# A change to a kernel

A Trainium2 kernel in raw Bass. Each change is traced through the code before it is run; then its result is given, and at the end why.

## The inputs

From the reference program:

~~~python
D_MODEL = 2048
BATCH = 1
SEQ = 256
DEPTH = 2
MEM_LEN = 256
N_MIXERS = 2
HEAD_DIM = 128
MIX_WIDTH = D_MODEL
CROSS_HEADS = 4
CROSS_WIDTH = CROSS_HEADS * HEAD_DIM
TOK_WIDTH = MIX_WIDTH - CROSS_WIDTH
CONV_WIDTH = 3
DIFF_HEAD_DIM = 64
DIFF_HEADS = TOK_WIDTH // (2 * DIFF_HEAD_DIM)
IN_WIDTH = 3 * TOK_WIDTH + CROSS_WIDTH + MIX_WIDTH
ROPE_THETA = 10000.0
RMS_EPS = 1e-6
Q_BLOCK = 128
NEG_BIG = -1e30
N_CONV_LAYERS = (DEPTH + 1) // 2
N_DIFF_LAYERS = DEPTH // 2
kernel_name = "hybrid_shortconv_diffattn_memxattn"
_drawn_inputs = setup_inputs
def setup_inputs(seed: int = 0) -> dict:
    key = jax.random.key(seed)
    ks = jax.random.split(key, 14)
    f32 = jnp.float32
    x = jax.random.normal(ks[0], (BATCH, SEQ, D_MODEL), f32)
    mem = jax.random.normal(ks[1], (BATCH, MEM_LEN, D_MODEL), f32)
    offsets = jax.random.randint(ks[2], (BATCH, 1), 0, 1024, dtype=jnp.int32)
    positions = offsets + jnp.arange(SEQ, dtype=jnp.int32)[None, :]
    pre_norm = 1.0 + 0.05 * jax.random.normal(ks[3], (DEPTH, D_MODEL), f32)
    post_norm = 1.0 + 0.05 * jax.random.normal(ks[4], (DEPTH, D_MODEL), f32)
    mem_norm = 1.0 + 0.05 * jax.random.normal(ks[5], (DEPTH, D_MODEL), f32)
    w_in = jax.random.normal(ks[6], (DEPTH, D_MODEL, IN_WIDTH), f32) * D_MODEL ** -0.5
    w_kv_mem = jax.random.normal(ks[7], (DEPTH, D_MODEL, 2 * CROSS_WIDTH), f32) * D_MODEL ** -0.5
    w_out = jax.random.normal(ks[8], (DEPTH, MIX_WIDTH, D_MODEL), f32) * MIX_WIDTH ** -0.5
    conv_w = jax.random.normal(ks[9], (N_CONV_LAYERS, TOK_WIDTH, CONV_WIDTH), f32) * CONV_WIDTH ** -0.5
    diff_lambda = 0.1 * jax.random.normal(ks[10], (N_DIFF_LAYERS, 4, DIFF_HEAD_DIM), f32)
    diff_subln = 1.0 + 0.05 * jax.random.normal(ks[11], (N_DIFF_LAYERS, 2 * DIFF_HEAD_DIM), f32)
    return {"x": x, "mem": mem, "positions": positions, "pre_norm": pre_norm,
            "post_norm": post_norm, "mem_norm": mem_norm, "w_in": w_in,
            "w_kv_mem": w_kv_mem, "w_out": w_out, "conv_w": conv_w,
            "diff_lambda": diff_lambda, "diff_subln": diff_subln}
def setup_inputs(seed=0):
    import zlib
    import numpy as np
    out = dict(_drawn_inputs(seed))
    spreads = {}
    factors = {'mem_norm': 8.0, 'diff_lambda': 4.473, 'diff_subln': 8.0}
    for name, (base, spread) in spreads.items():
        noise = np.random.default_rng([zlib.crc32(name.encode()), seed]).standard_normal(out[name].shape)
        drawn = base * np.exp(spread * noise) if base else spread * noise
        out[name] = __import__('jax').numpy.asarray(drawn.astype(out[name].dtype))
    for name, factor in factors.items():
        out[name] = (out[name] * factor).astype(out[name].dtype)
    return out
~~~

## The kernel

This version passes the check below. Parts that the changes do not touch are left out, as marked.

~~~python
import math
import numpy as np
import concourse.bass as bass
from concourse import mybir
D_MODEL, SEQ, MEM_LEN, DEPTH = 2048, 256, 256, 2
HEAD_DIM, CROSS_HEADS, DIFF_DIM, CONV_WIDTH = 128, 4, 64, 3
CROSS_WIDTH = CROSS_HEADS * HEAD_DIM
TOK_WIDTH = D_MODEL - CROSS_WIDTH
ROPE_THETA, RMS_EPS, NEG_BIG = 10000.0, 1e-6, -1e30
P = 128
KT = D_MODEL // P
TT = SEQ // P
BCOLS = 256
ACOLS = 512
UNIT = 1024
SLOTS = 4
B_UNITS = KT * BCOLS // UNIT
A_UNITS = KT * ACOLS // UNIT
B_KT = KT // B_UNITS
A_KT = KT // A_UNITS
PAIRS = TOK_WIDTH // BCOLS
QM_COL = 3 * TOK_WIDTH
GATE_COL = QM_COL + CROSS_WIDTH
XGATE_COL = GATE_COL + TOK_WIDTH
OUT_ORDER = [0, 2, 4, 6, 8, 12, 14, 10]
STORES = [(0, 0, 1024), (0, 1024, 2048)] + [(1, ACOLS * g, ACOLS * (g + 1)) for g in range(4)]
LAMBDA_INIT = 0.8 - 0.6 * math.exp(-0.3 * 1)
TWO_PI = (6.28125, 2029 / 2 ** 20, 2 * math.pi - 6.28125 - 2029 / 2 ** 20)
ROUND = 1.5 * 2.0 ** 23
PI_BELOW = 3.1415925
# ... lines 31 to 34 left out
G_MIX, U_MIX = 7, 32
# ... lines 36 to 39 left out
G_V, U_V = 40, 184
G_PAIR, U_PAIR = 43, 208
G_XG1, U_XG1 = 61, 280
G_OUT1, U_OUT1 = 63, 288
UNITS = U_OUT1 + 4 * A_UNITS
STEPS = KT // 2
N_MEM0, N_X, N_MEM1, N_H1 = 0, STEPS, 2 * STEPS, 3 * STEPS
def columns_before(G, row_groups):
    return G - row_groups
class Steps:
    def __init__(self, eng, sem, base=0):
        self.eng, self.sem, self.base, self.n = eng, sem, base, 0
    def did(self, ins):
        ins.then_inc(self.sem, 1)
        self.n += 1
    def need(self):
        if isinstance(self.base, int) and self.base + self.n == 0:
            return
        self.eng.wait_ge(self.sem, self.base + self.n)
def build(nc, x_in, mem_in, positions, pre_norm, post_norm, mem_norm, w_in, w_kv_mem, w_out,
          conv_w, diff_lambda, diff_subln, rope_consts, out):
    f32, f32r, i32 = mybir.dt.float32, mybir.dt.float32r, mybir.dt.int32
    ALU, ACT, AX = mybir.AluOpType, mybir.ActivationFunctionType, mybir.AxisListType.X
    def sb(name, shape, dt=f32):
        return nc.alloc_sbuf_tensor(name, shape, dt).ap()
    XA = sb("hT_split", [P, KT, 2 * SEQ], f32r)
    XC = sb("branchT_split", [P, KT, 2 * SEQ], f32r)
    xb_at = -(-nc.sbuf_base // 32) * 32
    XB = sb("memT_split", [P, KT, 2 * MEM_LEN], f32r)
    L1 = nc.alloc_sbuf_tensor_at("layer1_area", [P, KT * 2 * MEM_LEN], f32, offset=xb_at).ap()
    xres = sb("x_residual", [P, TT, D_MODEL])
    S = sb("stage_area", [P, 2 * D_MODEL])
    raw = sb("raw_ring", [P, SLOTS, UNIT])
    whi = sb("hi_ring", [P, SLOTS, UNIT], f32r)
    wlo = sb("lo_ring", [P, SLOTS, UNIT], f32r)
    kmT = sb("kmT", [P, CROSS_HEADS, MEM_LEN])
    vm = sb("vm", [P, MEM_LEN // P, CROSS_WIDTH])
    qmT = sb("qmT", [P, CROSS_HEADS, SEQ])
    area = sb("layer0_area", [P, D_MODEL + 4])
    small = sb("small_terms", [P, 2, 256])
    xgate = sb("cross_gate0", [P, CROSS_HEADS, SEQ])
    ident = sb("ident", [P, P])
    mask = sb("causal_mask", [P, P])
    cosT = sb("cosT", [P, SEQ])
    sinT = sb("sinT", [P, SEQ])
    mem_rstd_row = sb("mem_rstd_row", [P, MEM_LEN])
    gT = sb("normT", [P, 2 * DEPTH * KT])
    convw = sb("convw", [P, 2 * PAIRS * CONV_WIDTH])
    cols = sb("columns", [P, 96])
    mem_raw = S.rearrange("p (t d) -> p t d", t=TT)
    y_all = S.rearrange("p (t d) -> p t d", t=TT)
    V = S[:, 0:TT * TOK_WIDTH].rearrange("p (t d) -> p t d", t=TT)
# ... lines 92 to 96 left out
    def l1(at):
        return L1[:, at:at + 512]
# ... lines 99 to 125 left out
    subg_raw, o_eps = cols[:, 80:81], cols[:, 82:86]
    ps = nc.alloc_psum_tensor("psum", [P, 8, 512], f32).ap()
    def banks(s):
        return ps[:, 2 * s:2 * s + 2, :]
    score = ps[:, 4:8, :].rearrange("p (m b) c -> p m b c", b=2)
    score1 = score[:, :, 0, :].rearrange("p m (h k) -> p m h k", h=2)
    score0 = score[:, :, 1, 0:256].rearrange("p m (h k) -> p m h k", h=2)
    def sem(name):
        return nc.alloc_semaphore(name)
    raw_loaded = [sem(f"raw_loaded{i}") for i in range(SLOTS)]
    hi_ready, lo_ready = sem("hi_ready"), sem("lo_ready")
    unit_done, half_done = sem("unit_done"), sem("half_done")
    small_copied = sem("small_copied")
    bank_free = sem("bank_free")
    mem_loaded = [sem(f"mem_loaded{i}") for i in range(4)]
    x_loaded, rows_loaded, misc_loaded = sem("x_loaded"), sem("rows_loaded"), sem("misc_loaded")
    gpost_loaded, rot_loaded, out_stored = sem("gpost_loaded"), sem("rot_loaded"), sem("out_stored")
    late_loaded = sem("positions_lambda_loaded")
    mem_squared, x_squared, x_new = sem("mem_squared"), sem("x_squared"), sem("x_new")
    y_squared, y_taken = sem("y_squared"), sem("y_taken")
    ident_step, const_ready = sem("ident_step"), sem("const_ready")
    tr_done, tr_hi, tr_lo = sem("tr_done"), sem("tr_hi"), sem("tr_lo")
    norm_turned, norm_ready = sem("norm_turned"), sem("norm_ready")
    diag_ready, row_done, row_copied = sem("diag_ready"), sem("row_done"), sem("row_copied")
    xs_ready = sem("xs_ready")
    angle_ready, table_ready = sem("angle_ready"), sem("table_ready")
    km_ready = sem("km_ready")
    xs_done, xmax_ready, xexp_done, xprob_ready = (sem("xscore_done"), sem("xmax_ready"),
                                                   sem("xexp_done"), sem("xprob_ready"))
    xt_done, xpt_ready, xo_done, xo_taken = sem("xturn_done"), sem("xprobT_ready"), sem("xout_done"), sem("xout_taken")
    tanh_done, branch_ready = sem("tanh_done"), sem("branch_ready")
    rope_done, s_done, max_ready, exp_done = sem("rope_done"), sem("score_done"), sem("max_ready"), sem("exp_done")
    w_ready, wt_done, wt_ready = sem("weights_ready"), sem("weights_turned"), sem("weightsT_ready")
    pv_done, o_copied, on_ready, n_done, o_taken = sem("pv_done"), sem("o_copied"), sem("o_normed"), sem("o_turned"), sem("o_taken")
    out_ready = sem("out_ready")
    dve_step = sem("dve_step")
    X_SCALE, D_SCALE = HEAD_DIM ** -0.5, DIFF_DIM ** -0.5
    block_cm = nc.Block()
    block = block_cm.__enter__()
    @block.sync
    def _(sp):
        def unit(u, slot, dst, src):
            if not isinstance(u, int) or u >= SLOTS:
                sp.wait_ge(lo_ready, u - SLOTS + 1)
            sp.dma_start(dst, src).then_inc(raw_loaded[slot], 16)
        def column_group(u, w, col, at={}):
            w = w.rearrange("(k p) n -> p k n", p=P)
            for n in range(B_UNITS):
                if n in at:
                    at[n]()
                unit(u + n, n % SLOTS, raw[:, n % SLOTS, :].rearrange("p (k c) -> p k c", k=B_KT),
                     w[:, B_KT * n:B_KT * (n + 1), bass.ds(col, BCOLS)])
        def row_group(u, w, col, order):
            w = w.rearrange("(k p) n -> p k n", p=P)
            for n, k in enumerate(order):
                unit(u + n, n % SLOTS, raw[:, n % SLOTS, :].rearrange("p (k c) -> p k c", k=A_KT),
                     w[:, k:k + A_KT, col:col + ACOLS])
        in_order = list(range(0, KT, A_KT))
        mem_v = mem_in[0].rearrange("(t p) d -> p t d", p=P)
        def load_mem(i):
            sp.dma_start(mem_raw[:, :, 512 * i:512 * (i + 1)], mem_v[:, :, 512 * i:512 * (i + 1)])\
              .then_inc(mem_loaded[i], 16)
        def load_rest():
            sp.dma_start(xres, x_in[0].rearrange("(t p) d -> p t d", p=P)).then_inc(x_loaded, 16)
            sp.dma_start(cols[:, 0:2], rope_consts).then_inc(misc_loaded, 16)
            sp.dma_start(subg_raw, diff_subln[0].rearrange("(p a) -> p a", a=1)).then_inc(misc_loaded, 16)
            sp.dma_start(convw.rearrange("p (t k) -> p t k", k=CONV_WIDTH),
                         conv_w[0].rearrange("(t p) k -> p t k", p=P)).then_inc(misc_loaded, 16)
        first_loads = {i: lambda i=i: load_mem(i) for i in range(4)}
        other_loads = {1: load_rest}
        def memory(l, u):
            for i in range(2):
                column_group(u + B_UNITS * i, w_kv_mem[l], BCOLS * i, at=first_loads if l + i == 0 else
                             other_loads if l == 0 else {})
            row_group(u + 2 * B_UNITS, w_kv_mem[l], CROSS_WIDTH, in_order)
        memory(0, U_KM0)
# ... lines 202 to 213 left out
        for g in range(3):
            row_group(U_V + A_UNITS * g, w_in[1], 2 * TOK_WIDTH + ACOLS * g, in_order)
        def swap_halves(G, src, dst):
            sp.wait_ge(bank_free, G + 1)
            for b in range(4):
                o = 32 * (b ^ 1)
                sp.dma_start(dst[32 * b:32 * b + 32, :], src[o:o + 32, :]).then_inc(rot_loaded, 16)
        def pair(p, first=False):
            for g, col in enumerate((0, TOK_WIDTH, GATE_COL)):
                column_group(p * (3 * B_UNITS) + (U_PAIR + B_UNITS * g), w_in[1], p * BCOLS + col)
                if g == 0 and not first:
                    swap_halves(p * 3 + (G_PAIR - 2), kT, krot)
            swap_halves(p * 3 + G_PAIR, qT, qrot)
# ... lines 227 to 239 left out
    def _(pool):
        nc.gpsimd.memset(ident, 0.0).then_inc(ident_step, 1)
        nc.gpsimd.memset(mask, 0.0).then_inc(ident_step, 1)
        nc.gpsimd.memset(ones, 1.0).then_inc(const_ready, 1)
        pool.wait_ge(ident_step, 2)
        nc.gpsimd.affine_select(out=ident, in_=ident, compare_op=ALU.not_equal, fill=1.0, base=0,
                                pattern=[[-1, P]], channel_multiplier=1).then_inc(const_ready, 1)
        nc.gpsimd.affine_select(out=mask, in_=mask, compare_op=ALU.is_ge, fill=NEG_BIG, base=0,
                                pattern=[[-1, P]], channel_multiplier=1).then_inc(const_ready, 1)
    @block.tensor
    def _(pe):
        mm = nc.tensor.matmul
        def first_bank_wait(G):
            if not isinstance(G, int) or G >= 2:
                pe.wait_ge(bank_free, G - 1)
        def column_group(G, u, s, X, x_steps=None, at={}):
            first_bank_wait(G)
            for n in range(B_UNITS):
                if n in at:
                    at[n]()
                if x_steps is not None:
                    pe.wait_ge(tr_lo, x_steps + 2 * (n + 1))
                pe.wait_ge(lo_ready, u + n + 1)
                hi = whi[:, n % SLOTS, :].rearrange("p (k c) -> p k c", k=B_KT)
                lo = wlo[:, n % SLOTS, :].rearrange("p (k c) -> p k c", k=B_KT)
                for k in range(B_KT):
                    kt = B_KT * n + k
                    for c in range(2):
                        o = banks(s)[:, c, :]
                        mm(o, hi[:, k, P * c:P * (c + 1)], X[:, kt, :], start=kt == 0, stop=False)
                        last = mm(o[:, SEQ:], lo[:, k, P * c:P * (c + 1)], X[:, kt, 0:SEQ],
                                  start=False, stop=kt == KT - 1)
                last.then_inc(unit_done, 1)
        def row_group(G, u, s, X, order, before=None, at={}, half_first=False):
            first_bank_wait(G)
            steps = [(n, (0, 1)) for n in range(A_UNITS)]
            if half_first:
                steps = steps[:-SLOTS] + [(n, (t,)) for t in range(TT) for n in range(A_UNITS - SLOTS, A_UNITS)]
            for n, tiles in steps:
                if 0 in tiles:
                    if n in at:
                        at[n]()
                    if before:
                        before(n)
                    pe.wait_ge(lo_ready, u + n + 1)
                hi = whi[:, n % SLOTS, :].rearrange("p (k c) -> p k c", k=A_KT)
                lo = wlo[:, n % SLOTS, :].rearrange("p (k c) -> p k c", k=A_KT)
                for k in range(A_KT):
                    for t in tiles:
                        k0 = order[n]
                        xh = X[:, k0 + k, P * t:P * (t + 1)]
                        xl = X[:, k0 + k, SEQ + P * t:SEQ + P * (t + 1)]
                        o = banks(s)[:, t, :]
                        first, final = n == 0 and k == 0, n == len(order) - 1 and k == A_KT - 1
                        mm(o, xl, hi[:, k, :], start=first, stop=False)
                        mm(o, xh, lo[:, k, :], start=False, stop=False)
                        last = mm(o, xh, hi[:, k, :], start=False, stop=final)
                if 1 in tiles:
                    last.then_inc(unit_done, 1)
                elif n == A_UNITS - 1:
                    last.then_inc(half_done, 1)
        def turn(n, src, ready=None):
            if n >= 4:
                pe.wait_ge(tr_lo, n - 3)
            if ready:
                ready()
            for k in range(2):
                kt = 2 * (n % STEPS) + k
                for t in range(TT):
                    last = nc.tensor.transpose(ps[:, 4 + n % 4, 256 * k + P * t:256 * k + P * (t + 1)],
                                               src[:, t, P * kt:P * (kt + 1)], ident)
            last.then_inc(tr_done, 1)
        def cross_scores(l):
            pe.wait_ge(km_ready, l + 1)
            for h in range(CROSS_HEADS):
                for t in range(TT):
                    last = mm(ps[:, 4 + h, 256 * t:256 * (t + 1)], qmT[:, h, P * t:P * (t + 1)],
                              kmT[:, h, :], start=True, stop=True)
            last.then_inc(xs_done, 1)
        def cross_turn(l):
            pe.wait_ge(xprob_ready, l + 1)
            for h in range(CROSS_HEADS):
                for m in range(MEM_LEN // P):
                    for t in range(TT):
                        last = nc.tensor.transpose(ps[:, 4 + h, 256 * m + P * t:256 * m + P * (t + 1)],
                                                   xprob[l][:, 2 * h + t, P * m:P * (m + 1)], ident)
                last.then_inc(xt_done, 1)
        def cross_values(l):
            pe.wait_ge(xpt_ready, 4 * (l + 1))
            for h in range(CROSS_HEADS):
                for m in range(MEM_LEN // P):
                    last = mm(ps[:, 4 + h // 2, 256 * (h % 2):256 * (h % 2) + 256],
                              vm[:, m, P * h:P * (h + 1)], xprobT[l][:, h, 256 * m:256 * (m + 1)],
                              start=m == 0, stop=m == 1)
            last.then_inc(xo_done, 1)
        in_order = list(range(0, KT, A_KT))
        pe.wait_ge(const_ready, 3)
        pe.wait_ge(rows_loaded, 32)
        nc.tensor.transpose(ps[:, 7, 0:64], norm_rows, ident[0:64, 0:64]).then_inc(norm_turned, 1)
        def mem_turns(*steps):
            for n in steps:
                if n % 2 == 0:
                    pe.wait_ge(mem_loaded[n // 2], 16)
                if n == 3:
                    pe.wait_ge(norm_ready, 1)
                turn(N_MEM0 + n, mem_raw)
        def turns_of(first, steps, src, ready=None):
            def run():
                if ready:
                    ready()
                for n in steps:
                    turn(first + n, src)
            return run
        mem_turns(0, 1, 2, 3)
        column_group(G_KM0, U_KM0, 0, XB, x_steps=N_MEM0,
                     at={1: lambda: mem_turns(4, 5), 2: lambda: mem_turns(6, 7)})
        column_group(G_KM0 + 1, U_KM0 + B_UNITS, 1, XB)
        pe.wait_ge(diag_ready, 2)
        pe.wait_ge(tr_lo, STEPS)
        for t in range(TT):
            last = mm(ps[:, 7, P * t:P * (t + 1)], ones, diag[:, P * t:P * (t + 1)], start=True, stop=True)
        last.then_inc(row_done, 1)
        def x_ready():
            pe.wait_ge(xs_ready, 2)
            pe.wait_ge(row_copied, 1)
        row_group(G_VM0, U_VM0, 0, XB, in_order,
                  at={4: turns_of(N_X, range(4), xres, x_ready), 6: turns_of(N_X, range(4, 8), xres)})
        column_group(G_QM0, U_QM0, 1, XA, x_steps=N_X)
        for n in range(4):
            turn(N_MEM1 + n, mem_raw)
        column_group(G_QM0 + 1, U_QM0 + B_UNITS, 0, XA)
        for n in range(4, 8):
            turn(N_MEM1 + n, mem_raw)
        column_group(G_XG0, U_XG0, 1, XA)
        pe.wait_ge(bank_free, G_QM0 + 2)
        pe.wait_ge(tr_lo, N_MEM1 + STEPS)
        cross_scores(0)
        column_group(G_XG0 + 1, U_XG0 + B_UNITS, 0, XA)
        cross_turn(0)
        with pe.Fori(0, PAIRS) as j:
            for g in range(4):
                column_group(j * 4 + (G_MIX + g), j * (4 * B_UNITS) + (U_MIX + B_UNITS * g),
                             (G_MIX + g) % 2, XA)
        pe.wait_ge(bank_free, G_VM0 + 1)
        cross_values(0)
        def y_wait(i):
            pe.wait_ge(y_squared, 2 * i + 2)
        def branch_wait(counts):
            def before(n):
                if n in counts:
                    pe.wait_ge(branch_ready, counts[n])
            return before
        for g in range(4):
            if g >= 2:
                y_wait(g - 2)
            row_group(G_OUT0 + g, U_OUT0 + A_UNITS * g, (G_OUT0 + g) % 2, XC, OUT_ORDER,
                      before=branch_wait({0: PAIRS - 1, 5: PAIRS + 1}))
        y_wait(2)
        column_group(G_KM1, U_KM1, G_KM1 % 2, XB, x_steps=N_MEM1)
        y_wait(3)
        column_group(G_KM1 + 1, U_KM1 + B_UNITS, (G_KM1 + 1) % 2, XB)
        row_group(G_VM1, U_VM1, G_VM1 % 2, XB, in_order,
                  at={1: turns_of(N_H1, range(4), y_all, lambda: pe.wait_ge(xs_ready, 4)),
                      4: turns_of(N_H1, range(4, 8), y_all)})
        column_group(G_QM1, U_QM1, G_QM1 % 2, XA, x_steps=N_H1)
        column_group(G_QM1 + 1, U_QM1 + B_UNITS, (G_QM1 + 1) % 2, XA)
        for g in range(3):
# ... lines 407 to 410 left out
            elif g == 1:
                cross_turn(1)
            else:
                cross_values(1)
        def diff_turn(p):
            pe.wait_ge(w_ready, p + 1)
            for h in range(2):
                for b in range(3):
                    last = nc.tensor.transpose(ps[:, 4 + h, P * b:P * (b + 1)],
                                               prob[:, h, 0, P * b:P * (b + 1)], ident)
            last.then_inc(wt_done, 1)
        def diff_values(p):
            pe.wait_ge(wt_ready, p + 1)
            for h in range(2):
                o = ps[:, 6, 256 * h:256 * (h + 1)]
                v = [V[:, t, bass.ds(p * (2 * P) + P * h, P)] for t in range(TT)]
                mm(o[:, 0:P], probT[:, h, 0:P], v[0], start=True, stop=True)
                mm(o[:, P:], probT[:, h, P:2 * P], v[0], start=True, stop=False)
                last = mm(o[:, P:], probT[:, h, 2 * P:], v[1], start=False, stop=True)
            last.then_inc(pv_done, 1)
        def diff_out_turn(p):
            pe.wait_ge(on_ready, p + 1)
            for g in range(4):
                last = nc.tensor.transpose(ps[:, 7, P * g:P * (g + 1)], o_sb[:, g, :], ident)
            last.then_inc(n_done, 1)
        def diff_scores(p, first=False):
            pe.wait_ge(rope_done, p * 2 + 2)
            if not first:
                pe.wait_ge(o_taken, p)
            for m in range(2):
                for h in range(2):
                    for t in range(TT):
                        o = (score0 if t == 0 else score1)[:, m, h, :]
                        last = mm(o, q_of_map[m][:, 256 * h + P * t:256 * h + P * (t + 1)],
                                  kT[:, 256 * h:256 * h + P * (t + 1)], start=True, stop=True)
            last.then_inc(s_done, 1)
        def pair(p, s, first=False, second=False):
            G, u = p * 3 + G_PAIR, p * (3 * B_UNITS) + U_PAIR
            column_group(G, u, s, XA, at={} if first else {1: lambda: diff_scores(p - 1, second)})
            column_group(G + 1, u + B_UNITS, 1 - s, XA,
                         at={} if first else {2: lambda: diff_turn(p - 1), 3: lambda: diff_values(p - 1)})
            column_group(G + 2, u + 2 * B_UNITS, s, XA, at={} if first else {3: lambda: diff_out_turn(p - 1)})
        pair(0, G_PAIR % 2, first=True)
        pe.wait_ge(xo_taken, 1)
# ... lines 455 to 462 left out
        for g in range(4):
            if g >= 2:
                y_wait(4 + g - 2)
            row_group(G_OUT1 + g, U_OUT1 + A_UNITS * g, (G_OUT1 + g) % 2, XC, OUT_ORDER,
                      before=branch_wait({0: done0 + PAIRS - 1, 5: done0 + PAIRS, 6: done0 + PAIRS + 1,
                                          7: done0 + PAIRS + 2}),
                      at={4: lambda: diff_out_turn(PAIRS - 1)} if g == 0 else {},
                      half_first=g == 3)
    @block.scalar
    def _(act):
        run = nc.scalar.activation
        act.dma_start(norm_rows[0:32, :], pre_norm.rearrange("l (k p) -> (l k) p", p=P)).then_inc(rows_loaded, 16)
        act.dma_start(norm_rows[32:64, :], mem_norm.rearrange("l (k p) -> (l k) p", p=P)).then_inc(rows_loaded, 16)
        act.wait_ge(const_ready, 1)
        run(cols[:, 94:95], ones[:, 0:1], ACT.Copy)
        def high(u, n, n0=0):
            for i in range(n0, n):
                slot = i % SLOTS
                act.wait_ge(raw_loaded[slot], (u + (i - slot)) * (16 // SLOTS) + 16)
                if not isinstance(u, int) or u + i >= SLOTS:
                    act.wait_ge(unit_done, u + (i - SLOTS + 1))
                run(whi[:, slot, :], raw[:, slot, :], ACT.Copy).then_inc(hi_ready, 1)
        def take_small(G, u, s):
            act.wait_ge(unit_done, u + B_UNITS)
            if not isinstance(G, int) or G >= 1:
                act.wait_ge(bank_free, G)
            run(small, banks(s)[:, :, SEQ:], ACT.Copy).then_inc(small_copied, 1)
        def ahead(u, n, at):
            for i in range(n):
                if i in at:
                    at[i]()
                high(u + SLOTS, i + 1, i)
        def column_group(G, u, s, at={}):
            ahead(u, B_UNITS, at)
            take_small(G, u, s)
        def row_group(G, u, s, outs, scale=None, at={}):
            ahead(u, A_UNITS, at)
            act.wait_ge(unit_done, u + A_UNITS)
            act.wait_ge(bank_free, G)
            if scale is None:
                run(outs, banks(s), ACT.Copy).then_inc(bank_free, 1)
            else:
                run(outs[:, 0, :], banks(s)[:, 0, :], ACT.Copy, scale=scale[:, 0:1])
                run(outs[:, 1, :], banks(s)[:, 1, :], ACT.Copy, scale=scale[:, 1:2]).then_inc(bank_free, 1)
        def out_group(i, u, s, at={}):
            ahead(u, min(A_UNITS, UNITS - (u + SLOTS)), at)
            for t in range(TT):
                if i == 2 * 4 - 1 and t == 0:
                    act.wait_ge(half_done, 1)
                else:
                    act.wait_ge(unit_done, u + A_UNITS)
                if t == 1:
                    act.wait_ge(y_taken, i + 1)
                if i > 0:
                    act.wait_ge(y_squared, 2 * i + t - 1)
                c = 4 * t + i % 4
                run(y_junk[t], banks(s)[:, t, :], ACT.Square, accum_out=y_ss[:, c:c + 1])\
                    .then_inc(y_squared, 1)
        def squares(src, junk, dst, done):
            run(junk, src, ACT.Square, accum_out=dst).then_inc(done, 1)
        def turned(n, X, g0):
            act.wait_ge(tr_done, n + 1)
            for k in range(2):
                kt = 2 * (n % STEPS) + k
                last = run(X[:, kt, 0:256], ps[:, 4 + n % 4, 256 * k:256 * (k + 1)], ACT.Copy,
                           scale=gT[:, g0 + kt:g0 + kt + 1])
            last.then_inc(tr_hi, 1)
        def cross_exp(l):
            act.wait_ge(xmax_ready, l + 1)
            for g in range(2 * CROSS_HEADS):
                run(xprob[l][:, g, :], ps[:, 4 + g // 2, 256 * (g % 2):256 * (g % 2) + 256], ACT.Exp,
                    bias=xnegmax[:, g:g + 1], scale=X_SCALE, accum_out=xsum[:, g:g + 1]).then_inc(xexp_done, 1)
        def cross_take(l):
            for h in range(CROSS_HEADS):
                act.wait_ge(xt_done, 4 * l + h + 1)
                run(xprobT[l][:, h, :], ps[:, 4 + h, :], ACT.Copy).then_inc(xpt_ready, 1)
        def steps_of(first, steps, X, g0):
            return lambda: [turned(first + n, X, g0) for n in steps]
        act.wait_ge(norm_ready, 1)
        for n in range(STEPS):
            turned(N_MEM0 + n, XB, 2 * KT)
            if n % 2:
                high(0, n // 2 + 1, n // 2)
        column_group(G_KM0, U_KM0, 0)
        for t in range(TT):
            if t == 1:
                act.wait_ge(mem_squared, 1)
            for i in range(4):
                act.wait_ge(mem_loaded[i], 16)
            squares(mem_raw[:, t, :], gpost, ss[:, t:t + 1], mem_squared)
        column_group(G_KM0 + 1, U_KM0 + B_UNITS, 1)
        act.wait_ge(x_loaded, 16)
        for t in range(TT):
            act.wait_ge(*((x_squared, 1) if t else (mem_squared, 2)))
            squares(xres[:, t, :], gpost, ss[:, 2 + t:3 + t], x_squared)
        row_group(G_VM0, U_VM0, 0, vm, scale=mem_rstd,
                  at={4: steps_of(N_X, range(4), XA, 0), 6: steps_of(N_X, range(4, 8), XA, 0)})
        act.wait_ge(tr_lo, N_X + STEPS)
        act.dma_start(xres, x_in[0].rearrange("(t p) d -> p t d", p=P)).then_inc(x_loaded, 16)
        column_group(G_QM0, U_QM0, 1)
        for n in range(4):
            turned(N_MEM1 + n, XB, 3 * KT)
        column_group(G_QM0 + 1, U_QM0 + B_UNITS, 0)
        for n in range(4, 8):
            turned(N_MEM1 + n, XB, 3 * KT)
        def tanh_of(G, src, dst):
            act.wait_ge(bank_free, G + 1)
            run(dst, src, ACT.Tanh, scale=0.5).then_inc(tanh_done, 1)
        column_group(G_XG0, U_XG0, 1)
        tanh_of(G_XG0, val0, xin)
# ... lines 573 to 576 left out
        with act.Fori(0, PAIRS) as j:
            for g in range(4):
                G = j * 4 + (G_MIX + g)
# ... lines 580 to 590 left out
        column_group(G_KM1 + 1, U_KM1 + B_UNITS, (G_KM1 + 1) % 2)
        row_group(G_VM1, U_VM1, G_VM1 % 2, vm, scale=mem_rstd,
                  at={1: steps_of(N_H1, range(4), XA, KT), 4: steps_of(N_H1, range(4, 8), XA, KT)})
        act.wait_ge(tr_lo, N_H1 + STEPS)
        act.dma_start(pos_i, positions[0:1, :].partition_broadcast(P)[:, 0, :]).then_inc(late_loaded, 16)
        act.dma_start(lam_in, diff_lambda.rearrange("l a d -> l (a d)").partition_broadcast(P)[:, 0, :])\
# ... lines 597 to 599 left out
        def tables():
            act.wait_ge(angle_ready, 1)
            run(cosT, cosT, ACT.Sin)
            run(sinT, sinT, ACT.Sin)
            run(lam_exp, lam_dot, ACT.Exp).then_inc(table_ready, 1)
        for g in range(3):
            row_group(G_V + g, U_V + A_UNITS * g, (G_V + g) % 2, V[:, :, ACOLS * g:ACOLS * (g + 1)],
                      at={2: tables} if g == 2 else {})
            if g == 0:
                cross_exp(1)
            elif g == 1:
                cross_take(1)
        def take_weights(p):
            act.wait_ge(wt_done, p + 1)
            run(probT, ps[:, 4:6, 0:3 * P], ACT.Copy).then_inc(wt_ready, 1)
        def take_values(p):
            act.wait_ge(pv_done, p + 1)
            o = ps[:, 6, :].rearrange("p (g e) -> p g e", g=4)
            run(o_sb, o, ACT.Copy).then_inc(o_copied, 1)
            for g in range(4):
                run(o_sq[:, g, :], o[:, g, :], ACT.Square, accum_out=ss[:, 4 + g:5 + g]).then_inc(o_copied, 1)
        def exps(p):
            act.wait_ge(max_ready, p + 1)
            for m in range(2):
                for h in range(2):
                    for t in range(TT):
                        i = 4 * m + 2 * h + t
                        run(prob[:, h, m, P * t:P * (1 + 2 * t)], (score0 if t == 0 else score1)[:, m, h, :],
                            ACT.Exp, bias=xnegmax[:, i:i + 1], scale=D_SCALE,
                            accum_out=xsum[:, i:i + 1]).then_inc(exp_done, 1)
        def pair(p, s, first=False):
            G, u = p * 3 + G_PAIR, p * (3 * B_UNITS) + U_PAIR
            column_group(G, u, s, at={} if first else {2: lambda: exps(p - 1)})
            column_group(G + 1, u + B_UNITS, 1 - s,
                         at={} if first else {2: lambda: take_weights(p - 1), 3: lambda: take_values(p - 1)})
            column_group(G + 2, u + 2 * B_UNITS, s)
            tanh_of(G + 2, val1, tanh1)
# ... lines 637 to 649 left out
    def _(dve):
        V_ = nc.vector
        MULT, ADD, SUB, MAX, MIN = ALU.mult, ALU.add, ALU.subtract, ALU.max, ALU.min
        def low(u, n, n0=0):
            for i in range(n0, n):
                slot = i % SLOTS
                dve.wait_ge(hi_ready, u + (i + 1))
                V_.tensor_tensor(wlo[:, slot, :], raw[:, slot, :], whi[:, slot, :].bitcast(f32), SUB)\
                  .then_inc(lo_ready, 1)
        def combine(G, columns, u, s, dst):
            dve.wait_ge(lo_ready, u + (SLOTS + B_UNITS))
            dve.wait_ge(small_copied, columns + 1)
            V_.tensor_tensor(dst, banks(s)[:, :, 0:SEQ], small, ADD).then_inc(bank_free, 1)
        def ahead(u, n, at):
            for i in range(n):
                if i in at:
                    at[i]()
                low(u + SLOTS, i + 1, i)
        def column_group(G, columns, u, s, dst, at={}):
            ahead(u, B_UNITS, at)
            combine(G, columns, u, s, dst)
        def row_group(u, at={}):
            ahead(u, min(A_UNITS, UNITS - (u + SLOTS)), at)
        def turned(n, X, g0):
            dve.wait_ge(tr_hi, n + 1)
            for k in range(2):
                kt = 2 * (n % STEPS) + k
                last = V_.scalar_tensor_tensor(X[:, kt, 256:512], ps[:, 4 + n % 4, 256 * k:256 * (k + 1)],
                                               gT[:, g0 + kt:g0 + kt + 1], X[:, kt, 0:256].bitcast(f32),
                                               MULT, SUB)
            last.then_inc(tr_lo, 1)
        def rsqrt(st, dst, total, count, eps=None):
            w = dst.shape[1]
            v, t, i = rs_v[:, 0:w], rs_t[:, 0:w], rs_i[:, 0:w].bitcast(i32)
            st.need()
            if eps is None:
                st.did(V_.tensor_scalar(v, total, 1.0 / count, RMS_EPS, MULT, ADD))
            else:
                st.did(V_.scalar_tensor_tensor(v, total, 1.0 / count, eps, MULT, ADD))
            st.need()
            st.did(V_.tensor_scalar(i, v.bitcast(i32), 1, None, ALU.logical_shift_right))
            st.need()
            st.did(V_.tensor_scalar(dst.bitcast(i32), i, -1.0, float(0x5f3759df), MULT, ADD))
            for _ in range(3):
                st.need()
                st.did(V_.tensor_tensor(t, dst, dst, MULT))
                st.need()
                st.did(V_.scalar_tensor_tensor(t, t, -0.5, v, MULT, MULT))
                st.need()
                st.did(V_.scalar_tensor_tensor(dst, t, 1.5, dst, ADD, MULT))
        def split_branch(st, src, k):
            hi_v, lo_v = XC[:, k, 0:SEQ], XC[:, k, SEQ:]
            st.need()
            st.did(V_.tensor_scalar(hi_v, src, 1.0, None, MULT))
            st.need()
            V_.tensor_tensor(lo_v, src, hi_v.bitcast(f32), SUB).then_inc(branch_ready, 1)
        st = Steps(dve, dve_step)
        dve.wait_ge(norm_turned, 1)
        V_.tensor_copy(gT, ps[:, 7, 0:64]).then_inc(norm_ready, 1)
        dve.wait_ge(norm_ready, 1)
        def steps_of(first, steps, X, g0):
            return lambda: [turned(first + n, X, g0) for n in steps]
        def op(ins):
            st.did(ins)
            st.need()
        for n in range(STEPS):
            turned(N_MEM0 + n, XB, 2 * KT)
            if n % 2:
                low(0, n // 2 + 1, n // 2)
        column_group(G_KM0, 0, U_KM0, 0, kmT[:, 0:2, :])
        def mem_stat():
            dve.wait_ge(mem_squared, 2)
            rsqrt(st, mem_rstd, ss[:, 0:2], D_MODEL)
            st.need()
            dve.wait_ge(const_ready, 3)
            for t in range(TT):
                V_.tensor_scalar(diag[:, P * t:P * (t + 1)], ident, mem_rstd[:, t:t + 1], None, MULT)\
                  .then_inc(diag_ready, 1)
        column_group(G_KM0 + 1, 1, U_KM0 + B_UNITS, 1, kmT[:, 2:4, :], at={0: mem_stat})
        row = mem_rstd_row.unsqueeze(1).broadcast_to([P, CROSS_HEADS, MEM_LEN])
        def scale_keys(l):
            dve.wait_ge(bank_free, (G_KM0, G_KM1)[l] + 2)
            V_.tensor_tensor(kmT, kmT, row, MULT).then_inc(km_ready, 1)
        def take_row():
            dve.wait_ge(row_done, 1)
            V_.tensor_copy(mem_rstd_row, ps[:, 7, 0:256]).then_inc(row_copied, 1)
            dve.wait_ge(row_copied, 1)
            scale_keys(0)
        def scale_x(count, dst):
            dve.wait_ge(x_squared, count)
            rsqrt(st, x_rstd, ss[:, 2:4], D_MODEL)
            st.need()
            for t in range(TT):
                V_.tensor_scalar(dst[:, t, :], xres[:, t, :], x_rstd[:, t:t + 1], None, MULT).then_inc(xs_ready, 1)
        row_group(U_VM0, at={0: take_row, 1: lambda: scale_x(2, xres), 4: steps_of(N_X, range(4), XA, 0),
                             6: steps_of(N_X, range(4, 8), XA, 0)})
        column_group(G_QM0, 2, U_QM0, 1, qmT[:, 0:2, :])
        for n in range(4):
            turned(N_MEM1 + n, XB, 3 * KT)
        column_group(G_QM0 + 1, 3, U_QM0 + B_UNITS, 0, qmT[:, 2:4, :])
        for n in range(4, 8):
            turned(N_MEM1 + n, XB, 3 * KT)
        dve.wait_ge(misc_loaded, 16 * 3)
        op(V_.memset(upad[:, :, 0:2], 0.0))
        op(V_.tensor_scalar(subg, subg_raw, 0.5 * (1.0 - LAMBDA_INIT), None, MULT))
        def silu_twice(tanhs, tanh, gate, dst):
            dve.wait_ge(tanh_done, tanhs)
            return V_.scalar_tensor_tensor(dst, tanh, 1.0, gate, ADD, MULT)
        def cross_max(l):
            dve.wait_ge(xs_done, l + 1)
            op(V_.tensor_reduce(xmax, ps[:, 4:8, :].rearrange("p h (t k) -> p (h t) k", t=2), AX, MAX))
            V_.tensor_scalar(xnegmax, xmax, -X_SCALE, None, MULT).then_inc(xmax_ready, 1)
        def cross_normalise(l):
            dve.wait_ge(xexp_done, 8 * (l + 1))
            op(V_.reciprocal(xrcp, xsum))
            for g in range(8):
                last = V_.tensor_scalar(xprob[l][:, g, :], xprob[l][:, g, :], xrcp[:, g:g + 1], None, MULT)
                if g < 7:
                    st.did(last)
            last.then_inc(xprob_ready, 1)
        column_group(G_XG0, 4, U_XG0, 1, val0)
        op(silu_twice(1, xin, val0, xgate[:, 0:2, :]))
        cross_max(0)
        cross_normalise(0)
        column_group(G_XG0 + 1, 5, U_XG0 + B_UNITS, 0, val0)
        op(silu_twice(2, xin, val0, xgate[:, 2:4, :]))
        before_mix, MIX_STEPS = st.n, 11
        with dve.Fori(0, PAIRS) as j:
            st = Steps(dve, dve_step, before_mix + j * MIX_STEPS)
            G, c, u = j * 4 + G_MIX, j * 4 + columns_before(G_MIX, 1), j * (4 * B_UNITS) + U_MIX
            def mixer_group(g, dst):
                column_group(G + g, c + g, u + B_UNITS * g, (G_MIX + g) % 2, dst)
                dve.wait_ge(bank_free, G + (g + 1))
            mixer_group(0, xin)
            mixer_group(1, val0)
            st.did(V_.tensor_tensor(upad[:, :, 2:], val0, xin, MULT))
            st.need()
            for i in range(CONV_WIDTH):
                for t in range(2):
                    tap = convw[:, bass.ds(j * (2 * CONV_WIDTH) + (CONV_WIDTH * t + i), 1)]
                    uk = upad[:, t, i:i + SEQ]
                    if i == 0:
                        st.did(V_.tensor_scalar(conv[:, t, :], uk, tap, None, MULT))
                    else:
                        st.did(V_.scalar_tensor_tensor(conv[:, t, :], uk, tap, conv[:, t, :], MULT, ADD))
                st.need()
            mixer_group(2, val0)
            st.did(V_.tensor_tensor(conv, conv, val0, MULT))
# ... lines 798 to 804 left out
        dve.wait_ge(xo_done, 1)
        cross_o = ps[:, 4:6, :].rearrange("p b (h t) -> p (b h) t", h=2)
        op(V_.scalar_tensor_tensor(xg_flat, ps[:, 4:6, :].rearrange("p b c -> p (b c)"), 0.5, xg_flat, MULT, MULT))
        split_branch(st, xgate, slice(12, 16))
        def out_group(i, u, s, at={}):
            row_group(u, at)
            g, l = i % 4, i // 4
            dve.wait_ge(unit_done, u + A_UNITS)
            dve.wait_ge(gpost_loaded, 16 * (l + 1))
            part = slice(ACOLS * g, ACOLS * (g + 1))
            V_.tensor_tensor(y_all[:, 1, part], banks(s)[:, 1, :], gpost[:, part], MULT).then_inc(y_taken, 1)
            dve.wait_ge(y_squared, 2 * i + 1)
            V_.tensor_tensor(y_all[:, 0, part], banks(s)[:, 0, :], gpost[:, part], MULT).then_inc(bank_free, 1)
        def y_norm(tiles):
            op(V_.tensor_reduce(ss[:, tiles], y_ss.rearrange("p (t g) -> p t g", t=TT)[:, tiles, :], AX, ADD))
            rsqrt(st, y_rstd[:, tiles], ss[:, tiles], D_MODEL)
            st.need()
# ... lines 822 to 827 left out
        def add_y(t):
            V_.scalar_tensor_tensor(xres[:, t, :], y_all[:, t, :], y_rstd[:, t:t + 1], xres[:, t, :], MULT, ADD)\
              .then_inc(x_new, 1)
# ... lines 831 to 834 left out
        scale_keys(1)
        row_group(U_VM1, at={1: steps_of(N_H1, range(4), XA, KT), 4: steps_of(N_H1, range(4, 8), XA, KT)})
        for m in range(2):
            other = slice(DIFF_DIM * (1 - m), DIFF_DIM * (2 - m))
# ... lines 839 to 845 left out
        def angles():
# ... lines 847 to 849 left out
            op(V_.tensor_scalar(turns, sinT, 1.0 / (2 * math.pi), ROUND, MULT, ADD))
            op(V_.tensor_scalar(turns, turns, ROUND, None, SUB))
            for part in TWO_PI:
                op(V_.scalar_tensor_tensor(sinT, turns, -part, sinT, MULT, ADD))
# ... lines 854 to 873 left out
        mask4 = mask.unsqueeze(1).unsqueeze(1).broadcast_to([P, 2, 2, P])
        def two(ap):
            return ap.rearrange("p (c t) -> p c t", c=2)
        def rope(st, loads, t, rot, dsts):
            dve.wait_ge(rot_loaded, loads)
            st.did(V_.tensor_tensor(two(rot), two(rot), sin2, MULT))
            st.did(V_.tensor_tensor(two(t), two(t), cos2, MULT))
            st.need()
            for rows, dst in dsts:
                last = V_.tensor_tensor(dst[rows, :], t[rows, :], rot[rows, :], ADD)
            last.then_inc(rope_done, 1)
        def out_norm(st, p):
            dve.wait_ge(o_copied, p * 5 + 5)
            rsqrt(st, o_rstd, ss[:, 4:8], HEAD_DIM, o_eps)
            st.need()
            V_.tensor_tensor(o_sb, o_sb, o_rstd.unsqueeze(2).broadcast_to([P, 4, P]), MULT)\
              .then_inc(on_ready, 1)
        def out_take(st, p, parity):
            dve.wait_ge(n_done, p + 1)
            V_.scalar_tensor_tensor(br1, two(ps[:, 7, :]), subg, sgate[parity], MULT, MULT).then_inc(o_taken, 1)
            dve.wait_ge(o_taken, p + 1)
            split_branch(st, br1, bass.ds(p * 2, 2))
        def softmax_max(st, p):
            dve.wait_ge(s_done, p + 1)
            for sc in (score0, score1[:, :, :, P:]):
                st.did(V_.tensor_tensor(sc, sc, mask4, ADD))
            st.need()
            mx = xmax.rearrange("p (m h t) -> p m h t", m=2, h=2)
            st.did(V_.tensor_reduce(mx[:, :, :, 0], score0, AX, MAX))
            st.did(V_.tensor_reduce(mx[:, :, :, 1], score1, AX, MAX))
            st.need()
            V_.tensor_scalar(xnegmax, xmax, -D_SCALE, None, MULT).then_inc(max_ready, 1)
# ... lines 906 to 922 left out
            def rope_keys():
                rope(st, p * 128 + 128, kT, krot, [(slice(0, P), kT)])
# ... lines 925 to 944 left out
        def cross_branch(i, tanhs):
            G = G_XG1 + i
            dve.wait_ge(bank_free, G + 1)
            op(silu_twice(tanhs, tanh1, val1, val1))
            op(V_.scalar_tensor_tensor(val1, val1, 0.5, crossT1[:, 2 * i:2 * i + 2, :], MULT, MULT))
            split_branch(st, val1, slice(12 + 2 * i, 14 + 2 * i))
# ... lines 951 to 962 left out
        def finish(t, lo_col, hi_col):
            cols_ = slice(lo_col, hi_col)
            V_.scalar_tensor_tensor(xres[:, t, cols_], y_all[:, t, cols_], y_rstd[:, t:t + 1],
                                    xres[:, t, cols_], MULT, ADD).then_inc(out_ready, 1)
# ... lines 967 to 980 left out
_INS = ['x', 'mem', 'positions', 'pre_norm', 'post_norm', 'mem_norm', 'w_in', 'w_kv_mem', 'w_out',
        'conv_w', 'diff_lambda', 'diff_subln']
def kernel(**inputs):
# ... lines 984 to 987 left out
    def give(name, a):
        arrays[f"in_{name}_dram"] = a
        args.append(nc.dram_tensor(f"in_{name}_dram", a.shape, mybir.dt.from_np(a.dtype),
                                   kind="ExternalInput").ap())
# ... lines 992 to 997 left out
    args.append(nc.dram_tensor("out_0_dram", (1, SEQ, D_MODEL), mybir.dt.float32,
# ... lines 999 to 1003 left out
~~~

## The check

Each version is built for the chip and then run in the instruction-level simulator with its race detector on. The run must end, and the outputs must be finite and agree with the reference within bounds. A version can fail by a data race, a semaphore race, a deadlock, NaN or inf, wrong values, a read of memory that it has not written, or a refusal by the build. The simulator fills memory that was never written with NaN and refuses most reads of bytes that still belong to an earlier tile.

## Change 1, to the kernel above

~~~diff
--- before.py
+++ after.py
@@ -63,10 +63,12 @@
     def sb(name, shape, dt=f32):
         return nc.alloc_sbuf_tensor(name, shape, dt).ap()
     XA = sb("hT_split", [P, KT, 2 * SEQ], f32r)
+    xc_at = -(-nc.sbuf_base // 32) * 32
     XC = sb("branchT_split", [P, KT, 2 * SEQ], f32r)
     xb_at = -(-nc.sbuf_base // 32) * 32
     XB = sb("memT_split", [P, KT, 2 * MEM_LEN], f32r)
     L1 = nc.alloc_sbuf_tensor_at("layer1_area", [P, KT * 2 * MEM_LEN], f32, offset=xb_at).ap()
+    memT = nc.alloc_sbuf_tensor_at("memT_plain", [P, KT, MEM_LEN], f32, offset=xc_at).ap()
     xres = sb("x_residual", [P, TT, D_MODEL])
     S = sb("stage_area", [P, 2 * D_MODEL])
     raw = sb("raw_ring", [P, SLOTS, UNIT])
@@ -144,7 +146,7 @@
     mem_squared, x_squared, x_new = sem("mem_squared"), sem("x_squared"), sem("x_new")
     y_squared, y_taken = sem("y_squared"), sem("y_taken")
     ident_step, const_ready = sem("ident_step"), sem("const_ready")
-    tr_done, tr_hi, tr_lo = sem("tr_done"), sem("tr_hi"), sem("tr_lo")
+    mem_kept, tr_done, tr_hi, tr_lo = sem("memT_kept"), sem("tr_done"), sem("tr_hi"), sem("tr_lo")
     norm_turned, norm_ready = sem("norm_turned"), sem("norm_ready")
     diag_ready, row_done, row_copied = sem("diag_ready"), sem("row_done"), sem("row_copied")
     xs_ready = sem("xs_ready")
@@ -300,7 +302,7 @@
                     last.then_inc(half_done, 1)
         def turn(n, src, ready=None):
             if n >= 4:
-                pe.wait_ge(tr_lo, n - 3)
+                pe.wait_ge(mem_kept if n < STEPS + 4 else tr_lo, n - 3)
             if ready:
                 ready()
             for k in range(2):
@@ -365,14 +367,10 @@
         row_group(G_VM0, U_VM0, 0, XB, in_order,
                   at={4: turns_of(N_X, range(4), xres, x_ready), 6: turns_of(N_X, range(4, 8), xres)})
         column_group(G_QM0, U_QM0, 1, XA, x_steps=N_X)
-        for n in range(4):
-            turn(N_MEM1 + n, mem_raw)
         column_group(G_QM0 + 1, U_QM0 + B_UNITS, 0, XA)
-        for n in range(4, 8):
-            turn(N_MEM1 + n, mem_raw)
         column_group(G_XG0, U_XG0, 1, XA)
         pe.wait_ge(bank_free, G_QM0 + 2)
-        pe.wait_ge(tr_lo, N_MEM1 + STEPS)
+        pe.wait_ge(tr_lo, N_X + STEPS)
         cross_scores(0)
         column_group(G_XG0 + 1, U_XG0 + B_UNITS, 0, XA)
         cross_turn(0)
@@ -521,11 +519,19 @@
         def squares(src, junk, dst, done):
             run(junk, src, ACT.Square, accum_out=dst).then_inc(done, 1)
         def turned(n, X, g0):
-            act.wait_ge(tr_done, n + 1)
+            if n < N_X:
+                kt = 2 * n
+                act.wait_ge(tr_done, n + 1)
+                run(memT[:, kt:kt + 2, :], ps[:, 4 + n % 4, :].rearrange("p (k t) -> p k t", k=2), ACT.Copy)\
+                    .then_inc(mem_kept, 1)
+            if n < N_X or N_MEM1 <= n < N_H1:
+                act.wait_ge(mem_kept, min(n + 1, STEPS))
+            else:
+                act.wait_ge(tr_done, n + 1 if n < N_MEM1 else n + 1 - STEPS)
             for k in range(2):
                 kt = 2 * (n % STEPS) + k
-                last = run(X[:, kt, 0:256], ps[:, 4 + n % 4, 256 * k:256 * (k + 1)], ACT.Copy,
-                           scale=gT[:, g0 + kt:g0 + kt + 1])
+                src = memT[:, kt, :] if n < N_X or N_MEM1 <= n < N_H1 else ps[:, 4 + n % 4, 256 * k:256 * (k + 1)]
+                last = run(X[:, kt, 0:256], src, ACT.Copy, scale=gT[:, g0 + kt:g0 + kt + 1])
             last.then_inc(tr_hi, 1)
         def cross_exp(l):
             act.wait_ge(xmax_ready, l + 1)
@@ -674,9 +680,9 @@
             dve.wait_ge(tr_hi, n + 1)
             for k in range(2):
                 kt = 2 * (n % STEPS) + k
-                last = V_.scalar_tensor_tensor(X[:, kt, 256:512], ps[:, 4 + n % 4, 256 * k:256 * (k + 1)],
-                                               gT[:, g0 + kt:g0 + kt + 1], X[:, kt, 0:256].bitcast(f32),
-                                               MULT, SUB)
+                src = memT[:, kt, :] if n < N_X or N_MEM1 <= n < N_H1 else ps[:, 4 + n % 4, 256 * k:256 * (k + 1)]
+                last = V_.scalar_tensor_tensor(X[:, kt, 256:512], src, gT[:, g0 + kt:g0 + kt + 1],
+                                               X[:, kt, 0:256].bitcast(f32), MULT, SUB)
             last.then_inc(tr_lo, 1)
         def rsqrt(st, dst, total, count, eps=None):
             w = dst.shape[1]
@@ -773,6 +779,7 @@
         cross_normalise(0)
         column_group(G_XG0 + 1, 5, U_XG0 + B_UNITS, 0, val0)
         op(silu_twice(2, xin, val0, xgate[:, 2:4, :]))
+        dve.wait_ge(tr_lo, N_MEM1 + STEPS)
         before_mix, MIX_STEPS = st.n, 11
         with dve.Fori(0, PAIRS) as j:
             st = Steps(dve, dve_step, before_mix + j * MIX_STEPS)
~~~

### Trace

1. The hunks.
- H1: `memT` [P, 16, 256] f32 is placed at `xc_at`, over the first 16 KiB per partition of `XC` (32 KiB).
- H2: new semaphore `mem_kept`.
- H3: PE `turn` waits on `mem_kept` for n = 4..11, on `tr_lo` after that; PSUM banks 4..7.
- H4: the PE turns 16..23 go, with their waits `tr_lo` >= 13..20; the wait before `cross_scores(0)` falls from `tr_lo` 24 to 16.
- H5: ACT `turned` copies bank 4+n%4 to `memT` for n < 8, reads `memT` for n in 0..7 and 16..23, and lowers the `tr_done` count by 8 for n >= 24.
- H6: DVE `turned` reads `memT` for the same n.
- H7: DVE waits `tr_lo` >= 24 before the mixer loop.

Constants: STEPS = 8, N_MEM0 = 0, N_X = 8, N_MEM1 = 16, N_H1 = 24.

2. Counts. PE now turns 0..15 and 24..31, so `tr_done` reads n+1 for n < 16, and 17..24 for n = 24..31. ACT waits `n + 1 - STEPS`: n = 24 gives 17, n = 31 gives 24. These match. `mem_kept` ends at 8; PE's largest wait is n = 11: 8; ACT's is `min(n + 1, STEPS)` = 8. `tr_hi` and `tr_lo` still count 32. Each of these has one incrementing engine and every wait is reachable.

3. Legality. The new ACT copy reads a whole bank as [P, 2, 256] f32 and writes f32 in SBUF, as `take_small` does in form; ScalarE may read PSUM. DVE's `scalar_tensor_tensor` now has two SBUF tensor inputs and the scalar `gT`, all from partition 0. The Trainium skill, "VectorE: DVE Perf Modes", ties the hang and the refusal to inputs with different start partitions; these are equal. `memT` adds no space.

4. Writer and readers of `memT`. Trip n writes `memT[:, 2n:2n+2, :]` and increments `mem_kept`; ACT waits `mem_kept` >= n+1 before its scaled copies; DVE reads after `tr_hi` >= n+1, raised by the last of those copies. n = 0..7 cover kt 0..15 under the name `memT`. For n = 16..23, kt = 2(n%8)+k, all written by `mem_kept` = 8. Layout: bank column 256k + 128t equals `memT[kt][128t]`, so the values are those of the removed transposes.

5. Bank reuse for turns 4..15. Turn n overwrites the bank of turn n-4. For n-4 in 0..7 the only PSUM reader is now the ACT copy; n = 4 waits `mem_kept` >= 1, n = 11 waits 8. For n = 12, bank 4 of turn 8 is read by ACT and DVE; the wait is `tr_lo` >= 9, DVE's trip 8. Turn 3 on bank 7 keeps `norm_ready`. The `ones` matmul into bank 7 waits `tr_lo` >= 8, which follows `tr_hi` 8 and so `mem_kept` 8. Turn 11 follows `row_copied` in `x_ready`. All closed by those waits.

6. `cross_scores(0)` writes banks 4..7. Last readers are trips 12..15, covered by `tr_lo` >= 16. Trips 16..23 no longer touch PSUM. Turns 24..27 wait `tr_lo` >= 21..24, long met; their banks were guarded by other lines that the change leaves alone.

7. `XC` over `memT`. `split_branch` on DVE first writes `XC` in the mixer loop; the call is among the lines left out. H7 places `tr_lo` >= 24 ahead of the loop, and `tr_lo` 24 follows `tr_hi` 24, so both engines' reads of `memT` have finished. No later trip reads `memT`. This alias is ordered.

8. What else did the removed turns order? ACT trips 16..23 write `XB[:, kt, 0:256]` and DVE's write `XB[:, kt, 256:512]`. PE last reads `XB` in `row_group(G_VM0, ...)`. Formerly `tr_done` >= 17 came from a PE instruction after that group. Now ACT's own `row_group(G_VM0 ...)` holds `act.wait_ge(unit_done, u + A_UNITS)` before them, and DVE follows by `tr_hi`. `XB` is also written by trips 0..7 of the same engines; ACT waits `tr_lo` >= 16 before trip 16. The later read in `column_group(G_KM1 ... x_steps=N_MEM1)` waits `tr_lo` >= 18..24. Closed.

9. `mem_raw` lives in `S`; the removed turns read it. Removing reads only loosens demands. But the lowered wait also told PE, at `cross_scores(0)`, that DVE had passed trip 23. `cross_scores` reads `qmT` (`bank_free` >= G_QM0+2) and `kmT` (`km_ready` >= 1); both waits stay.

10. Can ACT and DVE now share a bank where `tr_lo` kept them apart? In trips 0..7 DVE leaves PSUM alone. The ACT copy of bank 7 at n = 3 follows `act.wait_ge(norm_ready, 1)`, which follows DVE's `gT` copy. `take_row` reads bank 7 after `row_done`, itself after `tr_lo` >= 8. In trips 8..15 DVE reads after `tr_hi` as before, and ACT returns to that bank only after PE's `tr_lo` wait. For trip 8 on bank 4: turn 8 waits `mem_kept` >= 5. Banks 0..3 depend on `bank_free`, `small_copied` and `unit_done` only.

11. Semaphore ordering of the lowered chain. Did `tr_lo` waits on PE order anything for `gT`, `whi`, `wlo`? `gT` is read by ACT and DVE after their `norm_ready` waits. `whi` and `wlo` use `hi_ready`, `lo_ready`, `unit_done`. `column_group(G_KM0 ... x_steps=N_MEM0)` still waits `tr_lo` >= 2, 4, 6, 8 before reading `XB`.

12. Deadlock. ACT trip 4 needs turn 4, issued at unit 1 of G_KM0, after unit 0 needs `tr_lo` 2 and `lo_ready` 1; ACT gives trips 0, 1 and `high` 0 first, DVE likewise. Turns 6, 7 need `mem_kept` 3, 4, already given. Turns 8..11 need `mem_kept` 5..8, given in the first loop. Trips 16..23 on ACT wait on nothing pending. H7 waits on DVE's own earlier increments. No cycle forms.

13. ACT neighbours. Consecutive `memT` copies write disjoint slices. ACT can run trips 16..19 ahead of DVE, each on its own kt; DVE's `tr_hi` >= n+1 is met only by in-order ACT increments. ACT's reload of `xres` keeps `tr_lo` >= 16. ACT trips 16..23 overwrite `XB` hi halves that DVE read in trips 0..7, covered by that same wait.

14. Values. ACT computes round(src·g) and DVE src·g − hi from the same f32 numbers; the plain Copy carries f32 to f32 without scale.

15. Weighing. No fault follows from the printed lines. The riskiest new access is the first `XC` write over `memT`, closed by `dve.wait_ge(tr_lo, N_MEM1 + STEPS)`; next is the rewrite of `XB`, closed by ACT's `unit_done` wait. Residual doubt lies in the placement at `xc_at` and in scratch aliases defined in lines left out. The version is expected to pass.

Verdict before the run: it passes the check (chance of passing: 82 in 100).

### Result

The version passed the check.

## Why change 1 passed

A near version failed with a data race:

~~~text
PsumBankConflict: PSUM bank conflict (core 0): DVE READ(psum) and the earlier Activation READ(psum) both use PSUM bank 4, partitions 0-31, and nothing orders them: the earlier instruction is Activation instruction #6 and engine DVE is only synchronized with Activation instructions through #5.
Prior Instruction I-4549 : ACT Activation out=[dt.float32@memT_plain_50_set:[[4096, 128], [1, 512]]] in=[dt.float32@psum_set+2048:[[4096, 128], [1, 512]], 0, 1, 0] func=ActivationFunctionType.Copy  update:S[memT_kept]++1
[cut]
~~~

From that version to this one:

~~~diff
--- before.py
+++ after.py
@@ -303,7 +303,5 @@
         def turn(n, src, ready=None):
             if n >= 4:
-                pe.wait_ge(tr_lo, n - 3)
-            if 4 <= n < STEPS + 4:
-                pe.wait_ge(mem_kept, n - 3)
+                pe.wait_ge(mem_kept if n < STEPS + 4 else tr_lo, n - 3)
             if ready:
                 ready()
@@ -522,18 +520,18 @@
             run(junk, src, ACT.Square, accum_out=dst).then_inc(done, 1)
         def turned(n, X, g0):
-            kept = N_MEM1 <= n < N_H1
-            if kept:
-                act.wait_ge(mem_kept, STEPS)
+            if n < N_X:
+                kt = 2 * n
+                act.wait_ge(tr_done, n + 1)
+                run(memT[:, kt:kt + 2, :], ps[:, 4 + n % 4, :].rearrange("p (k t) -> p k t", k=2), ACT.Copy)\
+                    .then_inc(mem_kept, 1)
+            if n < N_X or N_MEM1 <= n < N_H1:
+                act.wait_ge(mem_kept, min(n + 1, STEPS))
             else:
                 act.wait_ge(tr_done, n + 1 if n < N_MEM1 else n + 1 - STEPS)
             for k in range(2):
                 kt = 2 * (n % STEPS) + k
-                src = memT[:, kt, :] if kept else ps[:, 4 + n % 4, 256 * k:256 * (k + 1)]
+                src = memT[:, kt, :] if n < N_X or N_MEM1 <= n < N_H1 else ps[:, 4 + n % 4, 256 * k:256 * (k + 1)]
                 last = run(X[:, kt, 0:256], src, ACT.Copy, scale=gT[:, g0 + kt:g0 + kt + 1])
             last.then_inc(tr_hi, 1)
-            if n < N_X:
-                kt = 2 * n
-                run(memT[:, kt:kt + 2, :], ps[:, 4 + n % 4, :].rearrange("p (k t) -> p k t", k=2), ACT.Copy)\
-                    .then_inc(mem_kept, 1)
         def cross_exp(l):
             act.wait_ge(xmax_ready, l + 1)
@@ -683,5 +681,5 @@
             for k in range(2):
                 kt = 2 * (n % STEPS) + k
-                src = memT[:, kt, :] if N_MEM1 <= n < N_H1 else ps[:, 4 + n % 4, 256 * k:256 * (k + 1)]
+                src = memT[:, kt, :] if n < N_X or N_MEM1 <= n < N_H1 else ps[:, 4 + n % 4, 256 * k:256 * (k + 1)]
                 last = V_.scalar_tensor_tensor(X[:, kt, 256:512], src, gT[:, g0 + kt:g0 + kt + 1],
                                                X[:, kt, 0:256].bitcast(f32), MULT, SUB)
~~~

The most fragile place is the new ACT copy of bank `4 + n % 4` into `memT`. The deciding rule is in the Trainium skill, "PSUM — Partial Sum Buffer": two engines on one bank and quadrant at once collide, even when both only read. The message agrees.

In the near version, trips n < `N_X` issued that copy after `last.then_inc(tr_hi, 1)`, while DVE's `turned` still read the bank after `dve.wait_ge(tr_hi, n + 1)`. `tr_hi` covered only the scaled copies: "synchronized with Activation instructions through #5", with I-4549, the `memT` copy, as #6. Its input `psum_set+2048` is 4 × 512, bank 4, and its output carries no offset, which fits trip 0. The DVE reader is cut from the message and is likely the `scalar_tensor_tensor`. The original kernel was safe because `tr_hi` sat on ACT's last read of the bank.

In this version `src = memT[:, kt, :] if n < N_X or N_MEM1 <= n < N_H1` takes DVE off PSUM for trips 0..7. The copy comes first, and `act.wait_ge(mem_kept, min(n + 1, STEPS))` orders ACT's reads of `memT` after it; DVE follows through `tr_hi`. The alias with `XC` is held by `dve.wait_ge(tr_lo, N_MEM1 + STEPS)`; no run without that line is shown. No chip run is shown.

The trace in hindsight. Step 10 decided it: "In trips 0..7 DVE leaves PSUM alone" closes the conflict that the near version met, with steps 4 and 5 ordering `memT` and the bank reuse. No step that the verdict rests on proved false. The last sentence of step 10 is too narrow: `out_group` also orders banks 0..3 by `y_squared`, `y_taken` and `half_done`, which the change leaves alone. Step 15 ranked the `XC` alias as riskiest, whereas the failure shown is the ACT and DVE read of bank 4. Step 7 rested on a left-out call of `split_branch` in the mixer loop, step 6 on unnamed guards for turns 24..27, and step 9 did not see the left-out aliases. The pass settles, for the simulator, the doubts on the placement at `xc_at` and on those aliases.

To carry over. When a change adds a PSUM read on one engine to a bank that another engine also reads, check that the semaphore the second engine waits on covers the first engine's last access to that bank, or that the second engine reads an SBUF copy instead.
